# A change to a kernel

A Trainium2 kernel in Tile. Each change is traced through the code before it is run; then its result is given, and at the end why.

## The inputs

From the reference program:

~~~python
D_MODEL = 1024
BATCH = 1
SEQ = 256
DEPTH = 2
CTX_LEN = 256
GRID_W = 64
HEAD_DIM = 64
NA_HEADS = 6
NA_WIN_H = 8
NA_WIN_W = 16
NA_QBLK_W = 16
NA_KBLK_W = NA_QBLK_W + NA_WIN_W
SW_HEADS = 6
SW_KV_HEADS = 2
SW_WINDOW = 128
SW_BLOCK = 128
CONV_DIM = 256
CONV_WIDTH = 31
D_FF = 2816
ROPE_BASE = 10000.0
EPS = 1e-6
NEG_INF = -1e30
N_BRANCH = 3
N_MOD = 9
A_DIM = NA_HEADS * HEAD_DIM
B_Q_DIM = SW_HEADS * HEAD_DIM
B_KV_DIM = SW_KV_HEADS * HEAD_DIM
IN_DIM = 3 * A_DIM + B_Q_DIM + 2 * B_KV_DIM + 2 * CONV_DIM + N_BRANCH * D_MODEL
SPLIT_POINTS = (A_DIM, 2 * A_DIM, 3 * A_DIM, 3 * A_DIM + B_Q_DIM,
                3 * A_DIM + B_Q_DIM + B_KV_DIM, 3 * A_DIM + B_Q_DIM + 2 * B_KV_DIM,
                3 * A_DIM + B_Q_DIM + 2 * B_KV_DIM + 2 * CONV_DIM)
kernel_name = 'hybrid_natten_swa_conformer_prefix_dit_block'
_drawn_inputs = setup_inputs
def setup_inputs(seed: int = 0) -> dict:
    key = jax.random.key(seed)
    ks = jax.random.split(key, 32)
    f32 = jnp.float32
    D = D_MODEL
    nrm = lambda k, shape, fan_in: jax.random.normal(k, shape, f32) * fan_in ** -0.5
    small = lambda k, shape, s: jax.random.normal(k, shape, f32) * s
    return {
        'x': jax.random.normal(ks[0], (BATCH, SEQ, D), f32),
        'c': jax.random.normal(ks[1], (BATCH, D), f32),
        'ctx': jax.random.normal(ks[2], (BATCH, CTX_LEN, D), f32),
        'c_ctx': jax.random.normal(ks[3], (D,), f32),
        'w_ada': nrm(ks[4], (DEPTH, D, N_MOD * D), D),
        'b_ada': small(ks[5], (DEPTH, N_MOD * D), 0.02),
        'norm_g': 1.0 + small(ks[6], (DEPTH, 3, D), 0.05),
        'w_ffn1_gu': nrm(ks[7], (DEPTH, D, 2 * D_FF), D),
        'w_ffn1_down': nrm(ks[8], (DEPTH, D_FF, D), D_FF),
        'w_ffn2_gu': nrm(ks[9], (DEPTH, D, 2 * D_FF), D),
        'w_ffn2_down': nrm(ks[10], (DEPTH, D_FF, D), D_FF),
        'w_in': nrm(ks[11], (DEPTH, D, IN_DIM), D),
        'b_gate': small(ks[12], (DEPTH, N_BRANCH * D), 0.02),
        'na_rpb': small(ks[13], (DEPTH, NA_HEADS, 2 * NA_WIN_H - 1, 2 * NA_WIN_W - 1), 0.1),
        'sw_sink': small(ks[14], (DEPTH, SW_HEADS), 0.5),
        'conv_dw_w': nrm(ks[15], (DEPTH, CONV_WIDTH, CONV_DIM), CONV_WIDTH),
        'conv_dw_b': small(ks[16], (DEPTH, CONV_DIM), 0.02),
        'conv_ln_g': 1.0 + small(ks[17], (DEPTH, CONV_DIM), 0.05),
        'conv_ln_b': small(ks[18], (DEPTH, CONV_DIM), 0.02),
        'w_out_a': nrm(ks[19], (DEPTH, A_DIM, D), A_DIM),
        'w_out_b': nrm(ks[20], (DEPTH, B_Q_DIM, D), B_Q_DIM),
        'w_out_c': nrm(ks[21], (DEPTH, CONV_DIM, D), CONV_DIM),
        'w_out': nrm(ks[22], (DEPTH, D, D), D),
        'final_g': 1.0 + small(ks[23], (D,), 0.05),
    }
def setup_inputs(seed=0):
    import zlib
    import numpy as np
    out = dict(_drawn_inputs(seed))
    spreads = {}
    factors = {'b_gate': 8.0,
     'na_rpb': 8.0,
     'sw_sink': 8.0,
     'conv_dw_b': 7.482,
     'conv_ln_g': 3.814,
     'conv_ln_b': 8.0}
    for name, (base, spread) in spreads.items():
        noise = np.random.default_rng([zlib.crc32(name.encode()), seed]).standard_normal(out[name].shape)
        drawn = base * np.exp(spread * noise) if base else spread * noise
        out[name] = __import__('jax').numpy.asarray(drawn.astype(out[name].dtype))
    for name, factor in factors.items():
        out[name] = (out[name] * factor).astype(out[name].dtype)
    return out
~~~

## The kernel

This version passes the check below. Parts that the changes do not touch are left out, as marked.

~~~python
from collections import deque
from contextlib import ExitStack
from itertools import cycle
import numpy as np
import concourse.bass as bass
import concourse.tile as tile
from concourse import mybir
from concourse._compat import with_exitstack
F32 = mybir.dt.float32
F32R = mybir.dt.float32r
AF = mybir.ActivationFunctionType
ALU = mybir.AluOpType
AX = mybir.AxisListType
P = 128
D = 1024
KD = 8
NX = 256
NT = 512
DEPTH = 2
DFF = 2816
KF = 22
GRID_W = 64
WIN_W = 16
HD = 64
CONV_W = 31
CPAD = CONV_W // 2
EPS = 1e-6
NEG = -1e30
NMOD = 9
MT = NMOD * KD
QSCALE = HD ** -0.5
QA, KA, VA, QB, KB, VB, U, GT = 0, 384, 768, 1152, 1536, 1664, 1792, 2304
QB_ORDER = (0, 3, 1, 4, 2, 5)
V_C = 0
V_BADA = V_C + 2 * KD
V_NG = V_BADA + DEPTH * MT
V_FG = V_NG + DEPTH * 3 * KD
V_BG = V_FG + KD
V_CW = V_BG + DEPTH * 24
V_CB = V_CW + DEPTH * 2 * CONV_W
V_LG = V_CB + DEPTH * 2
V_LB = V_LG + DEPTH * 2
V_SK = V_LB + DEPTH * 2
V_N = V_SK + DEPTH * 6
C_COS = 0
C_SIN = C_COS + NX
C_MSW = C_SIN + NX
C_N = C_MSW + 3 * NX
SEG = NX + 2 * CPAD
PH_N = C_N + 2 * 2 * SEG
NQ = NX + 2
WB, WS = 8, 4
W_AHEAD = 3
N_AFTER = 300
N_EARLY = 2
N_WT = DEPTH * (2 * (2 * KF * KD + KD * KF) + 42 * KD + KD * (3 + 3 + 2) + KD * KD)
ADA_W = (KF - 2) * 2 * KD + 6 * KF
ADA_END = (48, 88, 128)
N_ADA = DEPTH * MT - 16
N_SLOTS = 62
LOOKAHEAD = 1
N_TAP = 3
N_TB = 2
N_RAWP = 4
N_WLP = 7
N_WHP = 8
N_YF = 1
N_ROT = 2
N_PF = 4
N_PT = 8
N_POOL = 2
CV_V = (1, 1)
CV_RATE = ((1, 2), (2, 5))
N_FIRST = {0: 3, 1: 7, 2: 5}
@with_exitstack
def dit_block_kernel(ctx, tc, xT, vec, ident_d, const, crow, gfin, rpb, ws, ada0, adaT, out):
    nc = tc.nc
    cpool = ctx.enter_context(tc.tile_pool(name="cpool", bufs=1))
    rawp = ctx.enter_context(tc.tile_pool(name="rawp", bufs=N_RAWP))
    whp = ctx.enter_context(tc.tile_pool(name="whp", bufs=N_WHP))
    wlp = ctx.enter_context(tc.tile_pool(name="wlp", bufs=N_WLP))
    slots = ctx.enter_context(tc.tile_pool(name="slots", bufs=N_SLOTS))
    small = ctx.enter_context(tc.tile_pool(name="small", bufs=8))
    psum = ctx.enter_context(tc.tile_pool(name="psum", bufs=8, space=bass.MemoryType.PSUM))
    plan = []
    uid = [0]
    def nm(s):
        uid[0] += 1
        return f"{s}_{uid[0]}"
    def S(dt=F32, name="s"):
        return slots.tile([P, 2 * NQ], dt, tag="s", name=nm(name))
    def S2(name):
        return S(F32R, name + "h"), S(F32R, name + "l")
    def ring(n, dt, name):
        return cycle([S(dt, name) for _ in range(n)])
    def PS(name="ps"):
        return psum.tile([P, NT], F32, tag="ps", name=nm(name))
    def f32(ap):
        return ap.bitcast(F32)
    def split(hi, lo, src):
        nc.scalar.activation(out=hi, in_=src, func=AF.Copy)
        nc.vector.tensor_tensor(out=lo, in0=src, in1=f32(hi), op=ALU.subtract)
    hx, hc = slice(0, NX), slice(NX, NT)
    half = (hx, hc)
    vt = cpool.tile([P, V_N], F32, name="vt")
    nc.scalar.dma_start(vt, vec)
    R = [cpool.tile([P, NT], F32, name=f"R{k}") for k in range(KD)]
    for k in range(KD):
        nc.sync.dma_start(R[k], xT[:, k, :])
    ident = cpool.tile([P, P], F32, name="ident")
    nc.scalar.dma_start(ident, ident_d)
    ones = cpool.tile([P, P], F32, name="ones")
    nc.vector.memset(ones, 1.0)
    onesC = cpool.tile([P, P], F32, name="onesC")
    nc.vector.memset(onesC, 1.0 / 256)
    oneD = cpool.tile([P, 1], F32, name="oneD")
    nc.vector.memset(oneD, 1.0 / D)
    eps = cpool.tile([P, 1], F32, name="eps")
    nc.vector.memset(eps, EPS)
    pick = cpool.tile([4, 2], F32, name="pick")
    nc.vector.tensor_tensor(out=pick, in0=ident[:4, 0:2], in1=ident[:4, 2:4], op=ALU.add)
    spare = cpool.tile([P, 1], F32, name="spare")
    junk = cpool.tile([P, NT], F32, name="junk")
    cs = S(name="cs")[:, :KD * 32].rearrange("p (k s) -> p k s", s=32)
    nc.gpsimd.memset(cs, 0.0)
    nc.scalar.activation(
        out=cs[:, :, 0:2], in_=vt[:, V_C:V_C + 2 * KD].rearrange("p (k s) -> p k s", s=2), func=AF.Silu
    )
    def phase():
        return cpool.tile([P, PH_N], F32, tag="phase", name=nm("phase"))
    mod, modA, modG = [], [], []
    for l in range(DEPTH):
        mod.append(cpool.tile([P, MT, 2], F32, name=f"mod{l}"))
        modA.append(cpool.tile([P, 3, KD, 2], F32, name=f"modA{l}"))
        modG.append(cpool.tile([P, 3, KD, 2], F32, name=f"modG{l}"))
    def shift(l, br, k, s):
        return mod[l][:, 3 * br * KD + k, s:s + 1]
    def mod_chunk(l, ch, ks=slice(0, KD)):
        br, what = divmod(ch, 3)
        n = ks.stop - ks.start
        src = mod[l][:, ch * KD + ks.start:ch * KD + ks.stop, :]
        if what == 1:
            tmp = small.tile([P, KD, 2], F32, tag="modt", name=nm("modt"), bufs=2)
            nc.vector.tensor_scalar(out=tmp[:, :n], in0=src, scalar1=1.0, scalar2=None, op0=ALU.add)
            o = V_NG + (l * 3 + br) * KD
            nc.vector.tensor_tensor(
                out=modA[l][:, br, ks], in0=tmp[:, :n],
                in1=vt[:, o + ks.start:o + ks.stop].unsqueeze(2).to_broadcast([P, n, 2]), op=ALU.mult,
            )
        elif what == 2:
            nc.vector.tensor_scalar(
                out=modG[l][:, br], in0=src, scalar1=0.5, scalar2=None, op0=ALU.mult
            )
    def ada_load(ch, h):
        raws = [S(name="araw") for _ in range(KD)]
        for k in range(KD):
            nc.sync.dma_start(raws[k][:, :NT], ada0[ch, h, k])
        return raws
    def ada_first(ch, raws):
        for h in range(2):
            pa = PS("ada")
            for k in range(KD):
                raw = raws[h][k]
                for j in range(4):
                    nc.tensor.matmul(
                        pa[32 * j:32 * j + 32, :P], cs[:, k, :], raw[:, j * P:(j + 1) * P],
                        start=(k == 0), stop=(k == KD - 1),
                    )
                if k < KD - 1:
                    yield
            sa = S(name="adas")
            nc.vector.tensor_copy(sa[:, :P], pa[:, :P])
            pt = PS("adat")
            nc.tensor.transpose(pt[:, :P], sa[:, :P], ident)
            ks = slice(4 * h, 4 * h + 4)
            o = V_BADA + ch * KD
            nc.vector.tensor_tensor(
                out=mod[0][:, ch * KD + ks.start:ch * KD + ks.stop, :],
                in0=pt[:, :P].rearrange("p (j q) -> p j q", q=32)[:, :, 0:2],
                in1=vt[:, o + ks.start:o + ks.stop].unsqueeze(2).to_broadcast([P, 4, 2]), op=ALU.add,
            )
            mod_chunk(0, ch, ks)
            yield
    class Ada:
        def __init__(self):
            self.n = 0
            self.rows = None
        def enter(self, late):
            self.rows = phase()[:, :2 * D].rearrange("p (s k) -> p s k", s=2)
            nc.vector.tensor_copy(self.rows[:, 0, 0:1], late)
            nc.gpsimd.dma_start(self.rows, crow.unsqueeze(0).to_broadcast([P, 2, D]))
            nc.scalar.activation(out=self.rows, in_=self.rows, func=AF.Silu)
        def run(self, n):
            for _ in range(n):
                l, t = divmod(self.n + 16, MT)
                if t % KD == 0:
                    self.acc = small.tile([P, KD, 2, 2], F32, tag="macc", name=nm("macc"), bufs=2)
                raw = rawp.tile([P, D], F32, tag="raw", name=nm("araw"))
                nc.sync.dma_start(raw, adaT[self.n])
                for s in range(2):
                    for h in range(2):
                        c = slice(h * NT, (h + 1) * NT)
                        nc.vector.tensor_tensor_reduce(
                            out=junk, in0=raw[:, c], in1=self.rows[:, s, c], scale=1.0, scalar=0.0,
                            op0=ALU.mult, op1=ALU.add, accum_out=self.acc[:, t % KD, s, h:h + 1],
                        )
                self.n += 1
                if t % KD == KD - 1:
                    c = slice(t + 1 - KD, t + 1)
                    m = mod[l][:, c, :]
                    nc.vector.tensor_tensor(out=m, in0=self.acc[..., 0], in1=self.acc[..., 1], op=ALU.add)
                    o = V_BADA + l * MT
                    nc.vector.tensor_tensor(
                        out=m, in0=m, in1=vt[:, o + c.start:o + c.stop].unsqueeze(2).to_broadcast([P, KD, 2]),
                        op=ALU.add,
                    )
                    mod_chunk(l, t // KD)
    ada = Ada()
    class Stream:
        def __init__(self):
            self.pos = 0
            self.made = 0
            self.ahead = 0
            self.blks = deque()
            self.raws = deque()
            self.loaded = 0
        def load(self):
            raw = rawp.tile([P, WB * P], F32, tag="raw", name=nm("raw"))
            nc.sync.dma_start(raw, ws[self.loaded])
            self.raws.append(raw)
            self.loaded += 1
        def make(self):
            o = self.made % WB * P
            if o == 0:
                if not self.raws:
                    self.load()
                self.raw = self.raws.popleft()
            hi = whp.tile([P, WS * P], F32R, tag="wh", name=nm("wh"))
            lo = wlp.tile([P, WS * P], F32R, tag="wl", name=nm("wl"))
            split(hi, lo, self.raw[:, o:o + WS * P])
            self.made += WS
            self.blks.append((hi, lo))
        def one(self, name, l, r, c):
            i = self.pos
            self.pos += 1
            plan.append((name, l, r, c))
            if i % WS == 0:
                if i:
                    self.blks.popleft()
                while self.made < min(i + (1 + self.ahead) * WS, N_WT):
                    self.make()
            o = (i % WS) * P
            return self.blks[0][0][:, o:o + P], self.blks[0][1][:, o:o + P]
        def col(self, name, l, c, n=KD):
            return [self.one(name, l, k * P, c) for k in range(n)]
        def wide(self, name, l, r, cs):
            o = (self.pos % WS) * P
            for c in cs:
                self.one(name, l, r, c)
            n = len(cs)
            return self.blks[0][0][:, o:o + n * P], self.blks[0][1][:, o:o + n * P]
    W = Stream()
    def mm3(ps, w, x, start, stop):
        (wh, wl), (xh, xl) = w, x
        nc.tensor.matmul(ps, wh, xh, start=start, stop=False)
        nc.tensor.matmul(ps, wh, xl, start=False, stop=False)
        nc.tensor.matmul(ps, wl, xh, start=False, stop=stop)
    def steps(ps, wts, xs, sl):
        n = len(wts)
        for k in range(n):
            mm3(ps[:, sl], wts[k], (xs[k][0][:, sl], xs[k][1][:, sl]), k == 0, k == n - 1)
            yield
    def gemm(*a):
        for _ in steps(*a):
            pass
    def inv_root(groups, nt, unit):
        pt = PS("sums")
        for t in range(nt):
            for i, g in enumerate(groups):
                nc.tensor.matmul(
                    pt[:, t:t + 1], g[:, t * P:(t + 1) * P], unit, start=i == 0, stop=i == len(groups) - 1
                )
        sd = small.tile([P, 4], F32, tag="sd", name=nm("sd"), bufs=2)
        nc.scalar.activation(out=sd[:, :nt], in_=pt[:, :nt], func=AF.Sqrt, bias=eps)
        nc.vector.reciprocal(out=sd[:, :nt], in_=sd[:, :nt])
        return sd
    def inv_rms(groups, nq, unit, out, new=S):
        nt = nq // P
        sd = inv_root(groups, nt, unit)
        dg = new(name="diag")
        for t in range(nt):
            nc.vector.tensor_scalar(
                out=dg[:, t * P:(t + 1) * P], in0=ident, scalar1=sd[:, t:t + 1], scalar2=None, op0=ALU.mult
            )
        yield
        pb = PS("rstd")
        nc.tensor.matmul(pb[:, :nq], ones, dg[:, :nq], start=True, stop=True)
        rs = new(name="rs")
        nc.scalar.activation(out=rs[:, :nq], in_=pb[:, :nq], func=AF.Copy)
        out.append(rs)
    class Norm:
        def __init__(self, l, br, sets):
            self.l, self.br, self.sets = l, br, sets
            self.nq = NX * len(sets)
            self.n_first = N_FIRST[len(sets)]
            self.Q = [None] * KD
            self.sq = None
            self.rs = None
            self.H = None
        def square(self, k, eng=None):
            full = slice(0, self.nq)
            sq = S(name="sq")
            nc.scalar.activation(out=sq[:, full], in_=R[k][:, full], func=AF.Square)
            if k == 0:
                self.sq = sq
                return
            if eng is None:
                eng = nc.vector if k == KD - 1 else nc.gpsimd
            a = self.sq
            eng.tensor_tensor(out=a[:, full], in0=a[:, full], in1=sq[:, full], op=ALU.add)
        def scale(self, k):
            l, br, n = self.l, self.br, len(self.sets)
            qh, ql = S2("q")
            for s in self.sets:
                A = modA[l][:, br, k, s:s + 1]
                q = slice(NQ * s, NQ * s + NX)
                nc.scalar.activation(out=qh[:, q], in_=R[k][:, half[s]], func=AF.Identity, scale=A)
                nc.vector.scalar_tensor_tensor(
                    out=ql[:, q], in0=R[k][:, half[s]], scalar=A, in1=f32(qh[:, q]),
                    op0=ALU.mult, op1=ALU.subtract,
                )
            b = mod[l][:, 3 * br * KD + k, :n].unsqueeze(2).to_broadcast([P, n, 2])
            bh, bl = (t.rearrange("p (s c) -> p s c", c=NQ)[:, :n, NX:] for t in (qh, ql))
            nc.scalar.activation(out=bh, in_=b, func=AF.Copy)
            nc.vector.tensor_tensor(out=bl, in0=b, in1=f32(bh), op=ALU.subtract)
            self.Q[k] = (qh, ql)
        def tile(self, k):
            self.square(k)
            self.scale(k)
        def first(self, fns, n):
            wts = [f() for f in fns[:n]]
            pss = [[PS("f") for _ in self.sets] for _ in wts]
            gen, res = None, []
            at = (2, 3) if len(self.sets) == 2 else (3, 6)
            for k in range(KD):
                if k == at[0]:
                    gen = inv_rms([self.sq], self.nq, oneD, res)
                if k in at:
                    next(gen, None)
                for i, w in enumerate(wts):
                    for s in self.sets:
                        self.on_q(pss[i][s], w, k, s)
            self.rs = res[0]
            self.H = []
            self.hidden(range(4))
            out = [self.parts(p) for p in pss]
            self.hidden(range(4, KD))
            for f in fns[n:]:
                w = f()
                p = [PS("f") for _ in self.sets]
                for k in range(KD):
                    for s in self.sets:
                        self.on_q(p[s], w, k, s)
                out.append(self.parts(p))
            return out
        def on_q(self, ps, w, k, s):
            q = slice(NQ * s, NQ * (s + 1))
            mm3(ps[:, :NQ], w[k], (self.Q[k][0][:, q], self.Q[k][1][:, q]), k == 0, k == KD - 1)
        def parts(self, p):
            out = []
            t = S(name="fs")
            for s in self.sets:
                b = small.tile([P, 1], F32, tag="fb", name=nm("fb"), bufs=16)
                nc.vector.tensor_copy(b, p[s][:, NX:NX + 1])
                sl = half[s]
                nc.vector.tensor_tensor(out=t[:, sl], in0=p[s][:, :NX], in1=self.rs[:, sl], op=ALU.mult)
                out.append((t[:, sl], sl, b))
            return out
        def hidden(self, ks):
            l, br = self.l, self.br
            full = slice(0, self.nq)
            for k in ks:
                h, lo = S2("H")
                t = S(name="nt")
                self.H.append((h, lo))
                if k >= KD - N_POOL:
                    nc.gpsimd.tensor_tensor(out=t[:, full], in0=R[k][:, full], in1=self.rs[:, full], op=ALU.mult)
                    for s in self.sets:
                        nc.scalar.activation(
                            out=t[:, half[s]], in_=t[:, half[s]], func=AF.Identity,
                            bias=shift(l, br, k, s), scale=modA[l][:, br, k, s:s + 1],
                        )
                    split(h[:, full], lo[:, full], t[:, full])
                    continue
                for s in self.sets:
                    sl = half[s]
                    nc.vector.scalar_tensor_tensor(
                        out=t[:, sl], in0=R[k][:, sl], scalar=modA[l][:, br, k, s:s + 1], in1=self.rs[:, sl],
                        op0=ALU.mult, op1=ALU.mult,
                    )
                for s in self.sets:
                    sl, B = half[s], shift(l, br, k, s)
                    nc.scalar.activation(out=h[:, sl], in_=t[:, sl], func=AF.Identity, bias=B)
                    nc.vector.scalar_tensor_tensor(
                        out=lo[:, sl], in0=t[:, sl], scalar=B, in1=f32(h[:, sl]), op0=ALU.add, op1=ALU.subtract,
                    )
    def traced():
        return len(nc.cur_bb.bb.instructions)
    def in_order(begin, end, n):
        prev = {}
        for j, i in enumerate(list(nc.cur_bb.bb.instructions)[begin:end + n], begin):
            if i.engine in prev:
                tc.add_manual_dep(i, prev[i.engine], mybir.DependencyInfo(
                    mybir.DependencyClass.NoSync, mybir.DependencyReason.DATA), reason="in_order")
            if j < end:
                prev[i.engine] = i.name
    class FirstNorm(Norm):
        def scale(self, k):
            qh, ql = S2("q")
            for s in self.sets:
                A, sl = modA[0][:, 0, k, s:s + 1], half[s]
                nc.scalar.activation(out=qh[:, sl], in_=R[k][:, sl], func=AF.Identity, scale=A)
                nc.vector.scalar_tensor_tensor(
                    out=ql[:, sl], in0=R[k][:, sl], scalar=A, in1=f32(qh[:, sl]),
                    op0=ALU.mult, op1=ALU.subtract,
                )
            self.Q[k] = (qh, ql)
        def first(self, fns, n):
            self.begin = traced()
            return self.blocks(fns)
        def done(self):
            in_order(self.begin, self.end, N_AFTER)
        def blocks(self, fns):
            wts, pss, gens, res = [], [], [], []
            def block():
                wts.append(fns[len(wts)]())
                pss.append(PS("f"))
                gens.append(steps(pss[-1], wts[-1], self.Q, slice(0, NT)))
            def go(gen, n=1):
                for _ in range(n):
                    next(gen, None)
            raws = [ada_load(1, 0)]
            for k in range(KD):
                self.square(k, nc.vector)
            W.load()
            W.load()
            raws.append(ada_load(1, 1))
            chunk = ada_first(1, raws)
            go(chunk, 2)
            norm = inv_rms([self.sq], self.nq, oneD, res)
            go(norm)
            go(chunk, 6)
            for k in range(4):
                if k % 2 == 0:
                    W.make()
                self.scale(k)
            block()
            for k in range(4):
                go(chunk)
                go(gens[0])
            block()
            for k in range(4):
                go(chunk)
                go(gens[1])
            zero = [ada_load(0, 0)]
            W.load()
            zero.append(ada_load(0, 1))
            zero = ada_first(0, zero)
            for k in range(4, KD):
                self.scale(k)
                go(zero)
            go(norm)
            self.rs = res[0]
            self.H = []
            for gen in gens:
                for _ in range(4):
                    go(zero)
                    go(gen)
                go(gen)
            block()
            self.hidden(range(4))
            for _ in gens[-1]:
                go(zero)
            go(zero, KD)
            b = mod[0][:, :KD, :]
            bb = cpool.tile([P, KD, 4], F32R, name="bb")
            split(bb[:, :, 0:2], bb[:, :, 2:4], b)
            pb = PS("fb")
            n = len(wts)
            for i, w in enumerate(wts):
                for k in range(KD):
                    for j in range(2):
                        nc.tensor.matmul(
                            pb[:4, i * P:(i + 1) * P], bb[:, k, :], w[k][j],
                            start=k == 0 and j == 0, stop=k == KD - 1 and j == 1)
            br = S(name="br")
            nc.vector.tensor_copy(br[:4, :n * P], pb[:4, :n * P])
            for _ in range(N_EARLY):
                W.make()
            self.end = traced()
            self.hidden(range(4, KD))
            pc = PS("fc")
            for i in range(n):
                nc.tensor.matmul(pc[:, 2 * i:2 * i + 2], br[:4, i * P:(i + 1) * P], pick, start=True, stop=True)
            sb = small.tile([P, 2 * n], F32, tag="sb", name=nm("sb"), bufs=1)
            nc.vector.tensor_copy(sb, pc[:, :2 * n])
            out = []
            for i, ps in enumerate(pss):
                t = S(name="fs")
                nc.vector.tensor_tensor(out=t[:, :NT], in0=ps, in1=self.rs[:, :NT], op=ALU.mult)
                out.append([(t[:, half[s]], half[s], sb[:, 2 * i + s:2 * i + s + 1]) for s in self.sets])
            return out
    def residual(l, br, f, ps, sets):
        for s in sets:
            nc.vector.scalar_tensor_tensor(
                out=R[f][:, half[s]], in0=ps[:, half[s]], scalar=modG[l][:, br, f, s:s + 1], in1=R[f][:, half[s]],
                op0=ALU.mult, op1=ALU.add,
            )
    def project(l, br, name, xs, sets, nxt, bg=lambda f: 0):
        for f in range(KD):
            ps = PS("pr")
            gemm(ps, W.col(name, l, f * P, len(xs)), xs, slice(0, NX * len(sets)))
            residual(l, br, f, ps, sets)
            nxt(f)
            if f == KD - 2:
                nc.scalar.activation(out=spare, in_=R[f][:, 0:1], func=AF.Sqrt, bias=eps, scale=0.0)
            ada.run(bg(f))
    def ffn(l, br, norm, nxt, ada_end=None):
        name = "w_ffn1" if br == 0 else "w_ffn2"
        sets = norm.sets
        full = slice(0, NX * len(sets))
        cols = [c for i in range(KF) for c in (i * P, DFF + i * P)]
        nf = norm.n_first
        todo = cols[nf:]
        pend = norm.first([lambda c=c: W.col(name + "_gu", l, c) for c in cols[:nf]], 3)
        if ada_end:
            ada.enter(mod[l][:, 3 * br * KD, 0:1])
        n0 = ada.n
        def bg(i):
            if not ada_end or i < 2:
                return 0
            at = min(i - 1, KF - 2) * 2 * KD + max(i + 1 - KF, 0) * KF
            return n0 + (ada_end - n0) * min(at, ADA_W) // ADA_W - ada.n
        G = []
        for i in range(KF):
            while len(pend) < 2:
                ps = PS("g")
                gemm(ps, W.col(name + "_gu", l, todo.pop(0)), norm.H, full)
                pend.append([(ps[:, full], full, None)])
            a, b = pend.pop(0), pend.pop(0)
            gh, gl = S2("g")
            g = S(name="g")
            if len(a) < len(b):
                ps, sl, _ = a[0]
                a = [(ps[:, half[s]], half[s], None) for s in sets]
            if len(b) < len(a):
                ps, sl, _ = b[0]
                b = [(ps[:, half[s]], half[s], None) for s in sets]
            for pa, pb in zip(a, b):
                sl = pa[1]
                if pa[2] is None:
                    nc.scalar.activation(out=g[:, sl], in_=pa[0], func=AF.Silu)
                else:
                    t, _, bias = pa
                    nc.scalar.activation(out=g[:, sl], in_=t, func=AF.Silu, bias=bias)
                if pb[2] is None:
                    nc.vector.tensor_tensor(out=g[:, sl], in0=pb[0], in1=g[:, sl], op=ALU.mult)
                else:
                    t, _, bias = pb
                    nc.vector.scalar_tensor_tensor(
                        out=g[:, sl], in0=t, scalar=bias, in1=g[:, sl], op0=ALU.add, op1=ALU.mult)
            split(gh[:, full], gl[:, full], g[:, full])
            G.append((gh, gl))
            ada.run(bg(i))
        if isinstance(norm, FirstNorm):
            norm.done()
        project(l, br, name + "_down", G, sets, nxt, lambda f: bg(KF + f))
    def middle(l, norm, nxt):
        last = l == DEPTH - 1
        full = slice(0, NT)
        qs = hx if last else full
        nst = 1 if last else 2
        sets = [0] if last else [0, 1]
        nu = 2 if last else 3
        def pair(name):
            if not last:
                return S2(name)
            t = S(F32R, name)
            return t[:, hx], t[:, hc]
# ... lines 590 to 596 left out
        def w_in(c):
            return W.col("w_in", l, c)
        cols = [KA + j * P for j in range(3)] + [U + 256, U]
        fb = norm.first([lambda c=c: w_in(c) for c in cols], 3)
        rows = (slice(0, HD), slice(HD, P))
        ka = []
        for parts in fb[:3]:
            kh, kl = S2("ka")
            for t, sl, b in parts:
                nc.scalar.activation(out=kh[:, sl], in_=t, func=AF.Identity, bias=b)
                nc.vector.scalar_tensor_tensor(
                    out=kl[:, sl], in0=t, scalar=b, in1=f32(kh[:, sl]), op0=ALU.add, op1=ALU.subtract)
            ka.append((kh, kl))
        sg = S(name="sg")
        for s, (pg, pu) in enumerate(zip(fb[3][:nst], fb[4])):
            t, sl, b = pg
            nc.vector.tensor_scalar(out=b, in0=b, scalar1=0.5, scalar2=None, op0=ALU.mult)
            nc.scalar.activation(out=sg[:, sl], in_=t, func=AF.Tanh, bias=b, scale=0.5)
            nc.gpsimd.tensor_scalar(
                out=sg[:, sl], in0=sg[:, sl], scalar1=1.0, scalar2=1.0, op0=ALU.mult, op1=ALU.add)
# ... lines 617 to 619 left out
        H = norm.H
        def block(c, sl):
            ps = PS("b")
            for _ in steps(ps, w_in(c), H, sl):
                yield
            return ps
        def now(gen):
            while True:
                try:
                    next(gen)
                except StopIteration as e:
                    return e.value
        pg = now(block(U + 256 + P, qs))
        sg = S(name="sg")
        nc.scalar.activation(out=sg[:, qs], in_=pg[:, qs], func=AF.Tanh, scale=0.5)
        pu = now(block(U + P, qs))
        nc.vector.scalar_tensor_tensor(
            out=hp[:, 1, :nst, CPAD:CPAD + NX],
# ... lines 638 to 641 left out
        def after(n, fn):
            due.append([n * (2 if last else 1), fn])
        def tick(n=1):
            for d in due:
                d[0] -= n
            while due and due[0][0] <= 0:
                due.pop(0)[1]()
        def flush():
            while due:
                due.pop(0)[1]()
        yc = []
        def conv():
            accs = [S(name="cacc") for _ in range(2)]
            cw = small.tile([P, 2 * CONV_W], F32, tag="cw", name=nm("cw"), bufs=1)
            o = V_CW + l * 2 * CONV_W
            nc.vector.tensor_scalar(
                out=cw, in0=vt[:, o:o + 2 * CONV_W], scalar1=0.5, scalar2=None, op0=ALU.mult)
            def wide(t):
                return t[:, qs].rearrange("p (s t) -> p s t", t=NX)
            for j in range(CONV_W):
                for c in range(2):
                    acc, o = accs[c], c * CONV_W + j
                    x, w = hp[:, c, :nst, j:j + NX], cw[:, o:o + 1]
                    if j == 0:
                        ob = V_CB + l * 2 + c
                        nc.vector.tensor_scalar(
                            out=wide(acc), in0=x, scalar1=w, scalar2=vt[:, ob:ob + 1], op0=ALU.mult, op1=ALU.add)
                    else:
                        nc.vector.scalar_tensor_tensor(
                            out=wide(acc), in0=x, scalar=w, in1=wide(acc), op0=ALU.mult, op1=ALU.add)
                    yield
            taps = ring(N_TAP, F32, "ctap")
            sq, res = [], []
            gen = []
            def new(name):
                return next(taps)
            def mean():
                pm = PS("cmean")
                for c in range(2):
                    nc.tensor.matmul(pm[:, qs], onesC, accs[c][:, qs], start=c == 0, stop=c == 1)
                for c in range(2):
                    nc.vector.tensor_tensor(out=accs[c][:, qs], in0=accs[c][:, qs], in1=pm[:, qs], op=ALU.subtract)
                    q = new("csq")
                    nc.scalar.activation(out=q[:, qs], in_=accs[c][:, qs], func=AF.Square)
                    sq.append(q)
                after(14, sums)
            def sums():
                gen.append(inv_rms(sq, qs.stop, onesC[:, 0:1], res, new))
                next(gen[0])
                after(14, rest)
            def rest():
                next(gen[0], None)
                for c in range(2):
                    t = accs[c]
                    og, ob = V_LG + l * 2 + c, V_LB + l * 2 + c
                    nc.vector.scalar_tensor_tensor(
                        out=t[:, qs], in0=t[:, qs], scalar=vt[:, og:og + 1], in1=res[0][:, qs],
                        op0=ALU.mult, op1=ALU.mult,
                    )
                    nc.gpsimd.tensor_scalar(
                        out=t[:, qs], in0=t[:, qs], scalar1=1.0, scalar2=vt[:, ob:ob + 1], op0=ALU.mult, op1=ALU.add)
                    g = new("cg")
                    nc.scalar.activation(out=g[:, qs], in_=t[:, qs], func=AF.Tanh, scale=0.5)
                    nc.vector.scalar_tensor_tensor(
                        out=t[:, qs], in0=g[:, qs], scalar=1.0, in1=t[:, qs], op0=ALU.add, op1=ALU.mult)
                    h, lo = pair("yc")
                    nc.scalar.activation(out=h[:, qs], in_=t[:, qs], func=AF.Copy, scale=0.5)
                    nc.vector.scalar_tensor_tensor(
                        out=lo[:, qs], in0=t[:, qs], scalar=0.5, in1=f32(h[:, qs]), op0=ALU.mult, op1=ALU.subtract)
                    yc.append((h, lo))
            after(10, mean)
        cv = conv()
        def run(gen, n):
            for _ in range(n):
                if next(gen, "end") == "end":
                    return
# ... lines 718 to 724 left out
        V = [[S(F32R, "v") for _ in range(2)] for _ in range(4)]
# ... lines 726 to 730 left out
        def query(j):
            ps = yield from block(QA + j * P, qs)
            qh, ql = pair("q")
            nc.scalar.activation(out=qh[:, qs], in_=ps[:, qs], func=AF.Copy, scale=-QSCALE)
            nc.vector.scalar_tensor_tensor(
                out=ql[:, qs], in0=ps[:, qs], scalar=-QSCALE, in1=f32(qh[:, qs]),
                op0=ALU.mult, op1=ALU.subtract)
            qa.append((qh, ql))
        def rope(ps, scale, sl):
            z, t = next(rots), next(rots)
            nc.scalar.activation(out=z[:, sl], in_=ps[:, sl], func=AF.Copy, scale=scale)
            for i in range(4):
                r, o = slice(i * 32, (i + 1) * 32), slice((i ^ 1) * 32, ((i ^ 1) + 1) * 32)
                nc.vector.scalar_tensor_tensor(
                    out=t[r, hx], in0=ps[o, hx], scalar=scale, in1=sinT[r], op0=ALU.mult, op1=ALU.mult)
            nc.gpsimd.tensor_tensor(out=z[:, hx], in0=z[:, hx], in1=cosT, op=ALU.mult)
            nc.gpsimd.tensor_tensor(out=z[:, hx], in0=z[:, hx], in1=t[:, hx], op=ALU.add)
            return z
        def key_b():
            ps = yield from block(KB, full)
            z = rope(ps, 1.0, full)
            kh, kl = S2("kb")
            split(kh[:, full], kl[:, full], z[:, full])
            kb.append((kh, kl))
        def query_b(j):
            ps = PS("qb")
            yield from steps(ps, [W.one("w_in_qb", l, k * P, j) for k in range(KD)], H, qs)
            z = rope(ps, -QSCALE, qs)
            qh, ql = pair("qx")
            split(qh[:, qs], ql[:, qs], z[:, qs])
            qb.append((qh, ql))
        M = [None] * KD
        gates, halves = {}, []
        def gate(b, f):
            pg = yield from block(GT + b * D + f * P, qs)
            if halves:
                g = halves.pop()
            else:
                t = S(name="gate")
                g = t[:, qs]
                if last:
                    halves.append(t[:, hc])
            o = b * KD + f
            nc.scalar.activation(out=g, in_=pg[:, qs], func=AF.Tanh, bias=hb[:, o:o + 1], scale=0.5)
            gates[b, f] = g
# ... lines 776 to 803 left out
        hb = small.tile([P, 24], F32, tag="hb", name=nm("hb"), bufs=2)
        o = V_BG + l * 24
        nc.vector.tensor_scalar(out=hb, in0=vt[:, o:o + 24], scalar1=0.5, scalar2=None, op0=ALU.mult)
        nsink = small.tile([P, 6], F32, tag="nsink", name=nm("nsink"), bufs=2)
        o = V_SK + l * 6
        nc.vector.tensor_scalar(out=nsink, in0=vt[:, o:o + 6], scalar1=-1.0, scalar2=None, op0=ALU.mult)
        class Pair:
            def __init__(self, kind, j):
                self.kind, self.j = kind, j
                self.tb = None
                self.pf = {}
                self.p = [{} for _ in range(2)]
            def bias(self):
                if self.kind or self.tb is not None:
                    return
                self.tb = []
                for s in range(2):
                    t = next(tbs)
                    v = t[:, :6 * GRID_W]
                    nc.scalar.dma_start(v, rpb[l, 2 * self.j + s])
                    nc.scalar.activation(out=v, in_=v, func=AF.Copy, scale=-1.0)
                    self.tb.append(t)
# ... lines 826 to 838 left out
            def soft(self, u, pss):
                self.pf[u] = [self.soft_one(u, s, ps) for s, ps in enumerate(pss)]
            def soft_one(self, u, s, ps):
                pf = next(pfs)
                st = small.tile([P, 8], F32, tag="st", name=nm("st"))
# ... lines 844 to 921 left out
        npv = [0]
        def chain(*gens):
            for g in gens:
                yield from g
        ahead = {b: [(b, f) for f in range(KD)] for b in range(3)}
        def some(b, n):
            out, ahead[b][:n] = ahead[b][:n], []
            return [gate(*bf) for bf in out]
# ... lines 930 to 939 left out
        def taps(n):
            a, b = CV_RATE[l]
            if n * a % b < a:
                run(cv, 1)
        def step(n):
            nonlocal done
            for _ in range(n):
                done += 1
                if next(fill, "end") == "end":
                    flush()
                    return
                taps(done)
                tick()
        us = [(h, u) for h in (Pair(kind, j) for kind in range(2) for j in range(3)) for u in range(nu)]
        us[0][0].bias()
        for n, _ in enumerate(chain(query(0), query(1))):
            taps(n)
        LA = LOOKAHEAD
        N = len(us)
        W.ahead = W_AHEAD
# ... lines 960 to 981 left out
        W.ahead = 0
# ... lines 983 to 987 left out
    def held(fn, k):
        if put_off:
            f, j = put_off.pop()
            f(j)
        if fn:
            put_off.append((fn, k))
    both = [0, 1]
    norm = FirstNorm(0, 0, both)
    norm.n_first = N_FIRST[0]
# ... lines 997 to 1000 left out
        norm, nxt = nxt, Norm(l, 2, [0] if last else both)
        middle(l, norm, nxt.tile)
        norm = nxt
# ... lines 1004 to 1013 left out
            def final(k):
                nxt.square(k)
                pt = PS("fin")
                for t in range(2):
                    nc.tensor.transpose(pt[:, t * P:(t + 1) * P], R[k][:, t * P:(t + 1) * P], ident)
                for t in range(2):
                    h, c = divmod(k * P, NT)
                    nc.vector.tensor_tensor(
                        out=fin[t][h][:, c:c + P], in0=pt[:, t * P:(t + 1) * P],
                        in1=gf[:, k * P:(k + 1) * P], op=ALU.mult)
            ffn(l, 2, norm, lambda k: held(final, k))
            held(None, None)
    sd = inv_root([nxt.sq], 2, oneD)
# ... lines 1027 to 1036 left out
def feature_tiles(v):
    v = np.asarray(v)
    return np.ascontiguousarray(v.reshape(-1, P).T)
# ... lines 1040 to 1059 left out
    xT = np.ascontiguousarray(tok.T.reshape(KD, P, NT).transpose(1, 0, 2))
    cc = np.stack([a["c"][0], a["c_ctx"]], axis=-1)
    cvec = np.ascontiguousarray(cc.reshape(KD, P, 2).transpose(1, 0, 2)).reshape(P, 2 * KD)
    cw = a["conv_dw_w"].reshape(DEPTH, CONV_W, 2, P).transpose(3, 0, 2, 1).reshape(P, -1)
    sink = np.broadcast_to(a["sw_sink"].reshape(1, -1), (P, DEPTH * 6))
    vec = np.concatenate(
        [cvec, feature_tiles(a["b_ada"]), feature_tiles(a["norm_g"]), feature_tiles(a["final_g"]),
         feature_tiles(a["b_gate"]), cw, feature_tiles(a["conv_dw_b"]), feature_tiles(a["conv_ln_g"]),
         feature_tiles(a["conv_ln_b"]), sink], axis=1)
# ... lines 1069 to 1099 left out
SHAPES = {
# ... lines 1101 to 1103 left out
def program(nc):
    args = [nc.dram_tensor(f"in_{n}_dram", s, F32, kind="ExternalInput").ap() for n, s in SHAPES.items()]
    out = nc.dram_tensor("out_0_dram", (NX, D), F32, kind="ExternalOutput").ap()
    with tile.TileContext(nc) as tc:
        return dit_block_kernel(tc, *args, out)
def kernel(**inputs):
    import concourse.bacc as bacc
    from concourse.bass_utils import run_bass_kernel_spmd
    nc = bacc.Bacc("TRN2", target_bir_lowering=False, num_devices=1)
    plan = program(nc)
    arrays = {f"in_{k}_dram": v for k, v in pack(inputs, plan).items()}
    r = run_bass_kernel_spmd(nc, [arrays], core_ids=[0])
    return r.results[0]["out_0_dram"].reshape(1, NX, D)
~~~

## The check

Each version is built for the chip and then run in the instruction-level simulator with its race detector on. The run must end, and the outputs must be finite and agree with the reference within bounds. A version can fail by a data race, a semaphore race, a deadlock, NaN or inf, wrong values, a read of memory that it has not written, or a refusal by the build. The simulator fills memory that was never written with NaN and refuses most reads of bytes that still belong to an earlier tile. Tile gives a tile its slot at its first write; tiles of one tag take their slots in the order in which the code first writes them, while other ready work may be reordered; a deadlock over slots is found when the kernel is built.

## Change 1, to the kernel above

~~~diff
--- before.py
+++ after.py
@@ -62,7 +62,7 @@
 N_TAP = 3
 N_TB = 2
 N_RAWP = 4
-N_WLP = 7
+N_WLP = 8
 N_WHP = 8
 N_YF = 1
 N_ROT = 2
@@ -71,7 +71,7 @@
 N_POOL = 2
 CV_V = (1, 1)
 CV_RATE = ((1, 2), (2, 5))
-N_FIRST = {0: 3, 1: 7, 2: 5}
+N_FIRST = {0: 4, 1: 7, 2: 5}
 @with_exitstack
 def dit_block_kernel(ctx, tc, xT, vec, ident_d, const, crow, gfin, rpb, ws, ada0, adaT, out):
     nc = tc.nc
@@ -103,14 +103,11 @@
     hx, hc = slice(0, NX), slice(NX, NT)
     half = (hx, hc)
     vt = cpool.tile([P, V_N], F32, name="vt")
-    nc.scalar.dma_start(vt, vec)
+    nc.scalar.dma_start(vt[:, :V_BADA], vec[:, :V_BADA])
+    nc.scalar.dma_start(vt[:, V_BADA:], vec[:, V_BADA:])
     R = [cpool.tile([P, NT], F32, name=f"R{k}") for k in range(KD)]
-    for k in range(KD):
-        nc.sync.dma_start(R[k], xT[:, k, :])
     ident = cpool.tile([P, P], F32, name="ident")
     nc.scalar.dma_start(ident, ident_d)
-    ones = cpool.tile([P, P], F32, name="ones")
-    nc.vector.memset(ones, 1.0)
     onesC = cpool.tile([P, P], F32, name="onesC")
     nc.vector.memset(onesC, 1.0 / 256)
     oneD = cpool.tile([P, 1], F32, name="oneD")
@@ -121,6 +118,7 @@
     nc.vector.tensor_tensor(out=pick, in0=ident[:4, 0:2], in1=ident[:4, 2:4], op=ALU.add)
     spare = cpool.tile([P, 1], F32, name="spare")
     junk = cpool.tile([P, NT], F32, name="junk")
+    nc.scalar.activation(out=spare, in_=oneD, func=AF.Silu)
     cs = S(name="cs")[:, :KD * 32].rearrange("p (k s) -> p k s", s=32)
     nc.gpsimd.memset(cs, 0.0)
     nc.scalar.activation(
@@ -140,7 +138,7 @@
         n = ks.stop - ks.start
         src = mod[l][:, ch * KD + ks.start:ch * KD + ks.stop, :]
         if what == 1:
-            tmp = small.tile([P, KD, 2], F32, tag="modt", name=nm("modt"), bufs=2)
+            tmp = small.tile([P, KD, 2], F32, tag="modt", name=nm("modt"), bufs=1)
             nc.vector.tensor_scalar(out=tmp[:, :n], in0=src, scalar1=1.0, scalar2=None, op0=ALU.add)
             o = V_NG + (l * 3 + br) * KD
             nc.vector.tensor_tensor(
@@ -290,11 +288,12 @@
         dg = new(name="diag")
         for t in range(nt):
             nc.vector.tensor_scalar(
-                out=dg[:, t * P:(t + 1) * P], in0=ident, scalar1=sd[:, t:t + 1], scalar2=None, op0=ALU.mult
+                out=dg[:, t * P:(t + 1) * P], in0=ident, scalar1=sd[:, t:t + 1], scalar2=256.0,
+                op0=ALU.mult, op1=ALU.mult,
             )
         yield
         pb = PS("rstd")
-        nc.tensor.matmul(pb[:, :nq], ones, dg[:, :nq], start=True, stop=True)
+        nc.tensor.matmul(pb[:, :nq], onesC, dg[:, :nq], start=True, stop=True)
         rs = new(name="rs")
         nc.scalar.activation(out=rs[:, :nq], in_=pb[:, :nq], func=AF.Copy)
         out.append(rs)
@@ -376,14 +375,23 @@
                 nc.vector.tensor_tensor(out=t[:, sl], in0=p[s][:, :NX], in1=self.rs[:, sl], op=ALU.mult)
                 out.append((t[:, sl], sl, b))
             return out
-        def hidden(self, ks):
+        def normed(self, k):
+            t = S(name="nt")
+            for s in self.sets:
+                sl = half[s]
+                nc.vector.scalar_tensor_tensor(
+                    out=t[:, sl], in0=R[k][:, sl], scalar=modA[self.l][:, self.br, k, s:s + 1], in1=self.rs[:, sl],
+                    op0=ALU.mult, op1=ALU.mult,
+                )
+            return t
+        def hidden(self, ks, nts=None):
             l, br = self.l, self.br
             full = slice(0, self.nq)
             for k in ks:
                 h, lo = S2("H")
-                t = S(name="nt")
                 self.H.append((h, lo))
                 if k >= KD - N_POOL:
+                    t = S(name="nt")
                     nc.gpsimd.tensor_tensor(out=t[:, full], in0=R[k][:, full], in1=self.rs[:, full], op=ALU.mult)
                     for s in self.sets:
                         nc.scalar.activation(
@@ -392,12 +400,7 @@
                         )
                     split(h[:, full], lo[:, full], t[:, full])
                     continue
-                for s in self.sets:
-                    sl = half[s]
-                    nc.vector.scalar_tensor_tensor(
-                        out=t[:, sl], in0=R[k][:, sl], scalar=modA[l][:, br, k, s:s + 1], in1=self.rs[:, sl],
-                        op0=ALU.mult, op1=ALU.mult,
-                    )
+                t = nts[k] if nts else self.normed(k)
                 for s in self.sets:
                     sl, B = half[s], shift(l, br, k, s)
                     nc.scalar.activation(out=h[:, sl], in_=t[:, sl], func=AF.Identity, bias=B)
@@ -439,69 +442,80 @@
             def go(gen, n=1):
                 for _ in range(n):
                     next(gen, None)
+            def load_x(ks):
+                for k in ks:
+                    nc.sync.dma_start(R[k], xT[:, k, :])
             raws = [ada_load(1, 0)]
-            for k in range(KD):
-                self.square(k, nc.vector)
+            W.load()
+            load_x(range(4))
+            W.load()
+            load_x(range(4, KD))
             W.load()
             W.load()
             raws.append(ada_load(1, 1))
             chunk = ada_first(1, raws)
-            go(chunk, 2)
-            norm = inv_rms([self.sq], self.nq, oneD, res)
-            go(norm)
-            go(chunk, 6)
-            for k in range(4):
-                if k % 2 == 0:
-                    W.make()
+            go(chunk, KD)
+            zero = [ada_load(0, 0), ada_load(0, 1)]
+            W.load()
+            zero = ada_first(0, zero)
+            self.scale(0)
+            block()
+            go(gens[0])
+            for k in range(1, 4):
                 self.scale(k)
-            block()
-            for k in range(4):
-                go(chunk)
                 go(gens[0])
             block()
+            go(gens[1], 4)
             for k in range(4):
-                go(chunk)
-                go(gens[1])
-            zero = [ada_load(0, 0)]
-            W.load()
-            zero.append(ada_load(0, 1))
-            zero = ada_first(0, zero)
+                self.square(k, nc.vector)
+            block()
+            go(gens[2], 4)
+            for k in range(4, KD):
+                self.square(k, nc.vector)
+            block()
+            go(gens[3], 4)
+            norm = inv_rms([self.sq], self.nq, oneD, res)
+            go(chunk, KD)
             for k in range(4, KD):
                 self.scale(k)
-                go(zero)
+                go(gens[0])
+            go(norm)
+            go(gens[1], 4)
             go(norm)
             self.rs = res[0]
-            self.H = []
-            for gen in gens:
-                for _ in range(4):
-                    go(zero)
-                    go(gen)
-                go(gen)
-            block()
-            self.hidden(range(4))
-            for _ in gens[-1]:
-                go(zero)
+            go(gens[2], 4)
+            nts = [self.normed(k) for k in range(KD - N_POOL)]
             go(zero, KD)
+            go(gens[3], 4)
             b = mod[0][:, :KD, :]
             bb = cpool.tile([P, KD, 4], F32R, name="bb")
-            split(bb[:, :, 0:2], bb[:, :, 2:4], b)
-            pb = PS("fb")
             n = len(wts)
-            for i, w in enumerate(wts):
-                for k in range(KD):
-                    for j in range(2):
-                        nc.tensor.matmul(
-                            pb[:4, i * P:(i + 1) * P], bb[:, k, :], w[k][j],
-                            start=k == 0 and j == 0, stop=k == KD - 1 and j == 1)
-            br = S(name="br")
-            nc.vector.tensor_copy(br[:4, :n * P], pb[:4, :n * P])
+            self.H, brs = [], []
+            for h in range(2):
+                ks = slice(4 * h, 4 * h + 4)
+                split(bb[:, ks, 0:2], bb[:, ks, 2:4], b[:, ks])
+                self.hidden(range(4 * h, min(4 * h + 4, KD - N_POOL)), nts)
+                pb = PS("fb")
+                for i, w in enumerate(wts):
+                    for k in range(ks.start, ks.stop):
+                        for j in range(2):
+                            nc.tensor.matmul(
+                                pb[:4, i * P:(i + 1) * P], bb[:, k, :], w[k][j],
+                                start=k == ks.start and j == 0, stop=k == ks.stop - 1 and j == 1)
+                br = S(name="br")
+                nc.vector.tensor_copy(br[:4, :n * P], pb[:4, :n * P])
+                brs.append(br)
+                if h == 0:
+                    go(zero, KD)
             for _ in range(N_EARLY):
                 W.make()
             self.end = traced()
-            self.hidden(range(4, KD))
+            self.hidden(range(KD - N_POOL, KD))
             pc = PS("fc")
             for i in range(n):
-                nc.tensor.matmul(pc[:, 2 * i:2 * i + 2], br[:4, i * P:(i + 1) * P], pick, start=True, stop=True)
+                for h, br in enumerate(brs):
+                    nc.tensor.matmul(
+                        pc[:, 2 * i:2 * i + 2], br[:4, i * P:(i + 1) * P], pick, start=h == 0, stop=h == 1)
             sb = small.tile([P, 2 * n], F32, tag="sb", name=nm("sb"), bufs=1)
             nc.vector.tensor_copy(sb, pc[:, :2 * n])
             out = []
~~~

### Trace

1. The hunks in order.
- Constants: `N_WLP` 7→8 (tag `wl`, one more 2048 B buffer per partition), and `N_FIRST[0]` 3→4.
- Setup: `vt` is loaded by two DMAs, the `R` loads move away, and `ones` is removed.
- A `Silu` of `oneD` into `spare` is added.
- `modt` goes from 2 buffers to 1.
- `inv_rms`: the diagonal is scaled by 256 and `onesC` is the stationary operand.
- `hidden` is split, with `normed` making `nt` tiles (tag `s`), optionally ahead of time.
- `FirstNorm.blocks` is rewritten: five `W.load()`, `load_x`, four column blocks in four `ps` banks, the bias matmuls in two halves (`pb`, `br` twice), and `pc` accumulated over the halves.

2. Space. Space. Growth is 2048 B for `wl`, less 512 for `ones`, less 64 for `modt`. The old margin may be small, so the bytes are added with 32-byte padding per partition:
- `raw` 4·4096=16384, `wh` 8·2048=16384, `wl` 16384. Sum 49152.
- `s`: 516·4=2064, padded to 2080, times 62 = 128960. Sum 178112.
- `vt`: 412 columns, padded to 1664. `R` 16384. `ident` and `onesC` 1024. Four small constants 128. `junk` 2048. Sum 199360.
- `phase`: 2424·4=9696. The mod tiles 1920. `bb` 128. Sum 211104.
- Printed `small` tags: `sd` 64, `fb` 512, `macc` 256, `modt` 64, `cw` 256, `hb` 192, `nsink` 64, `st` 256, `sb` 32 = 1696. Sum 212800.

The Trainium skill gives about 208 KiB usable, so almost nothing remains. Tiles in left-out lines cannot be counted. The printed total fits, narrowly, and this remains a residual risk.

3. `vt` and `spare`. `vt[:, :V_BADA]` covers columns 0 to 15, exactly what `cs` reads through `V_C + 2 * KD`. The second DMA covers 16 to 411. The ranges are disjoint and together complete. `spare` reads `oneD`, which `nc.vector.memset(oneD, 1.0 / D)` has written. Its later writer is the `Sqrt` activation, also on ScalarE. Closed.

4. Does anything still use `ones`? The one printed use was in `inv_rms`, now `onesC`. Each diagonal entry is sd·256, and the matmul multiplies by 1/256. Both are powers of two, so the sum is unchanged in value. `scalar1` is a `[P,1]` fp32 operand and `scalar2` an immediate, which VectorE accepts. The conv branch uses the same function with its own `new`, and the scaling cancels there too. The left-out lines are not visible.

5. `R`: who writes before the first read? `load_x(range(4))` and `load_x(range(4, KD))` are traced before any `self.scale` or `self.square` in `blocks`. The first printed reader is `self.scale(0)`. Lines 997 to 1000 are partly left out, but the printed constructors read no `R`. Closed by `load_x`.

6. Generator counts. `ada_first` yields seven times inside `k`, and once after `mod_chunk`, so eight `next` calls finish a half.
- `go(chunk, KD)` gives `modA[0]` for k=0..3, so `scale(0..3)` has its operand. The second `go(chunk, KD)` precedes `scale(4..7)`.
- `gens[0]`: 1 step after `scale(0)`, 3 in the loop, then 4 in the k=4..7 loop. Total 8, with each `Q[k]` set just before its step. The list `self.Q` is passed by reference, so late entries are seen.
- `gens[1]`, `gens[2]` and `gens[3]`: 4 and 4 each. Every bank receives its `stop` at k=7.
- `norm`: the first `go` makes sums and diagonal after all eight squares, and the second appends `rs` before `res[0]`. `normed` for k=0..5 then has `modA` and `rs`.

7. Can the fifth `W.load()` hang? `raw` has 4 buffers. Loads 0 to 3 fill them, and the fifth is traced before `block()` makes anything, so its slot comes only from makes 0 and 1, which are later in the code. On the sync queue the instructions before it include all `R`, `ada_load(1, *)` and `ada_load(0, *)`. After it, `blocks` issues no further sync DMA: four columns are 32 weight blocks, hence raws 0 to 3, and the `N_EARLY` makes take raw 4. Makes 0 and 1 need raw 0, a free `wh`/`wl` pair, and the ScalarE/VectorE work before them, which is fed by the loads ahead of the fifth. `in_order` chains each engine to its own predecessor only, so no edge makes a make wait on the fifth load. The wait ends once raw 0 is consumed.

8. `wh` and `wl`. Each column takes two makes, so four columns hold 8 of 8 in both pools, because `wts` is read again in the `pb` matmuls. With 7 `wl` the fourth column would have stuck; here it has its slot. The early makes need a ninth slot, whose last reader is the h=1 `pb` loop, traced earlier. That loop needs `go(zero, KD)`, also earlier. No cycle. At i=32 `one` pops block 7 and finds block 8 in front.

9. Tag `s`, 62 slots. Before `scale(0)`: `cs` 1, 16 `araw` of chunk 1 (8 done), 16 of chunk 0, one `adas`. At `nts`: `cs`, 16 zero raws, 8 `Q`, `rs`, 6 `nt`, plus passing tiles, about 34. Adding 8 `H` and `br` gives about 43, while `Q` and raws drain. In the feed-forward loop 44 `G` plus 16 `H` plus `g` is 61, as the later loop already required; the extra `fs` is gone by i=1. No ordering of first writes there needs a later release.

10. PSUM. Four `f` banks live long; `ada`, `adat`, `sums`, `rstd`, `fb` and `fc` pass through the other four. `pb` uses 4·128=512 fp32, exactly one bank. Its groups run one after another, so a `start` that clears the bank's written-bits (the Trainium skill on PSUM) hits only finished groups. `pc`: for i, h=0 starts and h=1 follows at once before the next i starts. Sums accumulate properly. `br` holds 512 of 516 columns.

11. Bias values. At h=0 `split` reads `b[:, 0:4]`, written by the first `go(zero, KD)`; `hidden(range(0, 4), nts)` reads the same shifts. At the end of h=0 the second half runs, then h=1 uses `b[:, 4:8]` and hidden 4, 5. `hidden(range(6, 8))` takes the GpSimd branch, touching only SBUF. `self.H` is appended in order 0 to 7. Halves of K sum in `pc`, so the bias equals the former single sum. `sb` columns run to 2·3+1=7 of 8.

12. Consumers. Four fns give two complete pairs in `pend`; `todo = cols[4:]` continues from i=2, and `plan` keeps the same column order, so packed weights agree. `modt` with one buffer merely orders two VectorE users.

13. Forecast: the dataflow, groups and slots close. The riskiest new access is the fifth `raw` load, closed by `self.raw = self.raws.popleft()` taking raw 0 without any sync work behind it. What stays open is SBUF space, with almost nothing left over the printed tiles and some lines unseen. A pass is the likelier result.

Verdict before the run: it passes the check (chance of passing: 82 in 100).

### Result

The version passed the check. It also gave the right result on a Trainium2 chip.

## Why change 1 passed

A near version deadlocked:

~~~text
DeadlockException: Deadlock detected!
Tile cw_2557_13820 (needed by I-13821, InstTensorScalarPtr from kernel.py::669) is waiting for a slot of tag 'cw' of pool 'small' (bufs=1); all of that tag's slots are held by cw_747_4011.
Tile raw_158_833 (needed by I-834, InstDMACopy from kernel.py::229) is waiting for a slot of tag 'raw' of pool 'rawp' (bufs=4); all of that tag's slots are held by araw_156_826, raw_13_141, raw_147_784, raw_42_232.
Tile wl_77_349 (needed by I-351, InstTensorTensor from kernel.py::102) is waiting for a slot of tag 'wl' of pool 'wlp' (bufs=7); all of that tag's slots are held by wl_46_241, wl_48_245, wl_57_280, wl_59_284, wl_66_312, wl_68_316, wl_75_345.
[cut]
~~~

From that version to this one (the hunks that bear on the fault; 5 others are left out):

~~~diff
--- before.py
+++ after.py
@@ -63,5 +63,5 @@
 N_TB = 2
 N_RAWP = 4
-N_WLP = 7
+N_WLP = 8
 N_WHP = 8
 N_YF = 1
~~~

`N_FIRST = {0: 4, ...}` together with the four `block()` calls makes `blocks` keep four weight columns alive. `col` takes `KD` = 8 tiles and `WS` is 4, so each column takes two makes: eight `wl` tiles. The later `pb` loop reads them all again through `w[k][j]`, so none is freed before it. `N_WLP = 8` keeps this right; `wh` already had eight.

The near version had `N_WLP = 7`. Its message names `wl_77_349` as waiting, with all seven slots held by `wl_46_241` to `wl_75_345`: the eighth tile. That fits the fourth column's second half. The release depends on readers traced later, which `in_order` keeps behind it on their engines. The `raw` and `cw` waits are likely consequences. The rule, that a tile needs a free slot at first write, comes from the message and the check's text.

The extra 2048 B is partly paid by dropping `ones` (512 B) and one `modt` buffer (64 B); `onesC` with `scalar2=256.0` preserves the value.

The order of the `pb` loop matters too. With k outside i in one bank, each later group's `start` would clear the written-bits (Trainium skill, PSUM), and three groups would lose their k = 0 part. Here each group finishes first.

The trace in hindsight. The forecast was right. Step 8 decided it: eight tiles, and "With 7 `wl` the fourth column would have stuck", which the near run confirms. One statement there is false: "The early makes need a ninth slot, whose last reader is the h=1 `pb` loop". Block 0 holds k = 0 to 3 of the first column, so its last reader is the h=0 loop; that loop releases four even blocks, enough for both early makes. Step 13 names the fifth `raw` load as riskiest; the `wl` count was the tight place. Step 2's sum recounts to 212800 B, barely within the about 208 KiB usable; the pass settles the doubt over unseen tiles. Steps 4 and 5 leaned partly on left-out lines.

To carry over. When a change holds more weight columns for a later second read, count the tiles held until that read against `bufs` of each pool, hi and lo alike.
